# A change to a kernel

A Trainium2 kernel in raw Bass for eight cores. Each change is traced through the code before it is run; then its result is given, and at the end why.

## The inputs

From the reference program:

~~~python
D_MODEL = 1024
BATCH = 8
SEQ = 2048
DEPTH = 1
DEC_BATCH = 128
DEC_SEQ = 8
PAST_LEN = 16384
PAGE_SIZE = 128
RET_HEADS = 4
RET_DK = D_MODEL // RET_HEADS
RET_DV = D_MODEL // RET_HEADS
RET_WIDTH = RET_HEADS * RET_DV
RET_CHUNK = 128
ROPE_BASE = 10000.0
CONV_DIM = D_MODEL
CONV_WIDTH = 3
MEM_LEN = 256
MEM_HEADS = 4
MEM_HEAD_DIM = D_MODEL // MEM_HEADS
MEM_WIDTH = MEM_HEADS * MEM_HEAD_DIM
N_BRANCH = 3
EPS = 1e-6
IN_SIZES = (RET_HEADS * RET_DK, RET_HEADS * RET_DK, RET_WIDTH, RET_WIDTH,
            CONV_DIM, CONV_DIM, CONV_DIM, CONV_DIM,
            MEM_WIDTH, MEM_WIDTH, N_BRANCH * D_MODEL)
IN_TOTAL = sum(IN_SIZES)
kernel_name = 'hybrid_retention_shortconv_memxattn_step'
def setup_inputs(seed: int = 0) -> dict:
    key = jax.random.key(seed)
    ks = jax.random.split(key, 24)
    f32 = jnp.float32
    nrm = lambda k, s, sc: jax.random.normal(k, s, f32) * sc
    return {
        'x_prompt': nrm(ks[0], (BATCH, SEQ, D_MODEL), 1.0),
        'x_sample': nrm(ks[1], (DEC_BATCH, DEC_SEQ, D_MODEL), 1.0),
        'state_ret': nrm(ks[2], (DEPTH, DEC_BATCH, RET_HEADS, RET_DK, RET_DV), 0.5),
        'state_conv': nrm(ks[3], (DEPTH, DEC_BATCH, CONV_WIDTH - 1, CONV_DIM), 1.0),
        'cache_mem_k': nrm(ks[4], (DEPTH, DEC_BATCH, MEM_LEN, MEM_HEADS, MEM_HEAD_DIM), 1.0),
        'cache_mem_v': nrm(ks[5], (DEPTH, DEC_BATCH, MEM_LEN, MEM_HEADS, MEM_HEAD_DIM), 1.0),
        'mem_prompt': nrm(ks[6], (BATCH, MEM_LEN, D_MODEL), 1.0),
        'norm_g': 1.0 + nrm(ks[7], (DEPTH, D_MODEL), 0.02),
        'w_in': nrm(ks[8], (DEPTH, D_MODEL, IN_TOTAL), D_MODEL ** -0.5),
        'b_gate': nrm(ks[9], (DEPTH, N_BRANCH * D_MODEL), 0.02),
        'ret_norm_g': 1.0 + nrm(ks[10], (DEPTH, RET_HEADS, RET_DV), 0.02),
        'conv_w': nrm(ks[11], (DEPTH, CONV_WIDTH, CONV_DIM), CONV_WIDTH ** -0.5),
        'conv_b': nrm(ks[12], (DEPTH, CONV_DIM), 0.02),
        'w_ret_o': nrm(ks[13], (DEPTH, RET_WIDTH, D_MODEL), RET_WIDTH ** -0.5),
        'w_conv_o': nrm(ks[14], (DEPTH, CONV_DIM, D_MODEL), CONV_DIM ** -0.5),
        'w_mem_o': nrm(ks[15], (DEPTH, MEM_WIDTH, D_MODEL), MEM_WIDTH ** -0.5),
        'w_out': nrm(ks[16], (DEPTH, D_MODEL, D_MODEL), D_MODEL ** -0.5),
        'mem_norm_g': 1.0 + nrm(ks[17], (DEPTH, D_MODEL), 0.02),
        'w_mem_kv': nrm(ks[18], (DEPTH, D_MODEL, 2 * MEM_WIDTH), D_MODEL ** -0.5),
        'final_norm_g': 1.0 + nrm(ks[19], (D_MODEL,), 0.02),
    }
~~~

## The kernel

This version passes the check below. Parts that the changes do not touch are left out, as marked.

~~~python
import contextlib
import numpy as np
import concourse.bass as bass
import concourse.mybir as mybir
from concourse.bass_utils import run_bass_kernel_spmd
F32 = mybir.dt.float32
BF16 = mybir.dt.bfloat16
AF = mybir.ActivationFunctionType
ALU = mybir.AluOpType
AX = mybir.AxisListType
NCORES = 8
D = 1024
# ... lines 13 to 16 left out
NT = LP + NS
# ... lines 18 to 21 left out
GROUPS = [(0, 512), (512, 512), (1024, 512), (1536, 512), (2048, 128)]
COMPUTE = ('pe', 'act', 'dve', 'pool')
ENGS = ('pe', 'act', 'dve', 'pool', 'sp')
class Buf:
    __slots__ = ('name', 'last_w', 'reads', 'excl')
    def __init__(self, name='', excl=False):
        self.name = name
        self.last_w = None
        self.reads = []
        self.excl = excl
class Op:
    __slots__ = ('eng', 'idx', 'fn', 'waits', 'signal', 'sem', 'val', 'is_dma', 'signo', 'tag')
# ... lines 34 to 36 left out
        self.fn = fn
# ... lines 38 to 51 left out
class Plan:
# ... lines 53 to 60 left out
    def _dep(self, ev, d, kind):
        if d is ev:
            return
        if d.is_dma:
# ... lines 65 to 69 left out
            ev.waits.append((d.sem, need))
# ... lines 71 to 78 left out
        ev.waits.append(d)
    def op(self, eng, fn, reads=(), writes=(), dma_sem=None, is_out=False):
        reads = _flat(reads)
        writes = _flat(writes)
        st = self.streams[eng]
        ev = Op(eng, len(st), fn, dma_sem is not None)
# ... lines 85 to 113 left out
        if dma_sem is not None:
# ... lines 115 to 118 left out
            if is_out:
                self.out_sems.add(dma_sem)
        st.append(ev)
        return ev
    def emit(self, nc):
# ... lines 124 to 130 left out
        with contextlib.ExitStack() as es:
            esem = {e: es.enter_context(nc.semaphore('c_' + e)) for e in COMPUTE}
# ... lines 133 to 223 left out
def build_nc(stop=99, dbg=0):
    consts, CDX, CDS = _consts()
# ... lines 226 to 243 left out
    nrp = dout("nrp", [4, 256, 256]); nrs = dout("nrs", [32, 128, 1024])
    ncp = dout("ncp", [2, D]); ncs = dout("ncs", [NB * 2, D])
    nmk = dout("nmk", [D, 256]); nmv = dout("nmv", [256, D])
    P = Plan()
    with contextlib.ExitStack() as es:
# ... lines 249 to 252 left out
        hT = sb("hT", [128, 8, NT], BF16)
        ob = sb("ob", [128, 8, NT], BF16)
        mgd = sb("mgd", [128, 8, NT], BF16)
        B_hTa = Buf('hTa'); B_hTb = Buf('hTb'); B_hT = [B_hTa, B_hTb]
        B_ob = [[Buf('ob') for _ in GROUPS] for _ in range(8)]
# ... lines 258 to 275 left out
        psf = [psb("psf%d" % i, [128, 512], F32) for i in range(6)]
        psh = [psb("psh%d" % i, [128, 1024], BF16) for i in range(2)]
        B_psf = [Buf('psf%d' % i, True) for i in range(6)]
        B_psh = [Buf('psh%d' % i, True) for i in range(2)]
        free_f = list(range(6))
        free_h = list(range(2))
        def falloc():
            return free_f.pop(0)
        def ffree(i):
            free_f.append(i)
# ... lines 286 to 302 left out
        hbt = sb("hbt", [128, 2 * D], BF16)
        hb = [hbt[:, i * D:(i + 1) * D] for i in range(2)]
        B_hb = [Buf('hb0'), Buf('hb1')]
# ... lines 306 to 312 left out
        stgt = sb("stgt", [128, D])
        stg = [stgt[:, i * 512:(i + 1) * 512] for i in range(2)]
        B_stg = [Buf('stg0'), Buf('stg1')]
        NTF = 4
        tf = [sb("tf%d" % i, [128, 512])[:] for i in range(NTF)]
        B_tf = [Buf('tf%d' % i) for i in range(NTF)]
# ... lines 319 to 327 left out
        NTH = 4
        th_ = [sb("th%d" % i, [128, 1024], BF16) for i in range(NTH)]
        B_th = [Buf('th%d' % i) for i in range(NTH)]
        th_i = [0]
        def tha():
            i = th_i[0] % NTH
            th_i[0] += 1
            return i
        def sl(g):
            return slice(GROUPS[g][0], GROUPS[g][0] + GROUPS[g][1])
        def ld(dst, src, sem, extra=()):
            P.op('sp', lambda e: e.dma_start(out=dst, in_=src), writes=[B_c] + list(extra), dma_sem=sem)
# ... lines 340 to 359 left out
        def wissue(upto, after=()):
# ... lines 361 to 373 left out
        def wdone():
            wstate['done'] += 1
            wissue(wstate['done'] + NSLOT)
        wstate['done'] = 0
        wissue(1)
        def mm(out, lhsT, rhs, start, stop, reads, wbuf):
            P.op('pe', lambda e: e.matmul(out, lhsT=lhsT, rhs=rhs, start=start, stop=stop), reads=reads, writes=[wbuf])
# ... lines 381 to 410 left out
        P.op('sp', lambda e: e.dma_start(out=gaux[:], in_=norm_g.partition_broadcast(128)), writes=[B_gaux], dma_sem='gaux')
        P.tag = 'p2'
        for i in range(4):
            _v, _b = arF.view(i * 1024, 1024); xbuf.append(_v); B_x.append(_b)
            _v, _b = arH.view(i * 1024, 1024); hb.append(_v); B_hb.append(_b)
# ... lines 416 to 420 left out
                P.op('sp', lambda e, t=t, xi=xi: e.dma_start(out=xbuf[xi][:], in_=xtile_src(t)),
                     writes=[B_x[xi]], dma_sem='x%d' % xi)
# ... lines 423 to 426 left out
        wissue(NSLOT, after=B_hT)
        def project_items(bidx, first, hook=None):
            for j in range(4):
                W, BW = wget()
                for c2 in range(2):
                    fc = j * 2 + c2
                    for g in range(5):
# ... lines 434 to 443 left out
                        ti = tfa()
# ... lines 445 to 469 left out
        def pull(it, n):
            for _ in range(n):
                if next(it, None) is None:
                    return
# ... lines 474 to 478 left out
        _v, BL_scT = arF.view(0, 256); scT = _v.rearrange("p (c r) -> p c r", c=8)
        sctm, BL_sctm = arF.view(256, 1024, parts=32)
        pre = []; B_pre = []
        for i in range(2):
            _v, _b = arF.view(1280 + i * 768, 514); pre.append(_v); B_pre.append(_b)
        _v, BL_preS = arF.view(2816, 160); preS = _v.rearrange("p (b r) -> p b r", r=10)
        nct = []; B_nct = []
        for _off in (3072, 256):
            _v, _b = arF.view(_off, 1024, parts=16); nct.append(_v); B_nct.append(_b)
        P.op('sp', lambda e: e.dma_start(out=sctm[:], in_=sconv), writes=BL_sctm, dma_sem='sctm')
# ... lines 489 to 497 left out
        for i in range(2):
            _v, _b = arH.view(i * 2048, 2048); memx.append(_v.bitcast(F32)); B_memx.append(_b)
            _v, _b = arH.view(4096 + i * 1024, 1024); memb.append(_v); B_memb.append(_b)
        _v, BL_memT = arH.view(6144, 2048); memT = _v.rearrange("p (k m) -> p k m", k=8)
        def mem_norm(t):
            if t == 0:
                P.op('sp', lambda e: e.dma_start(out=gaux[:], in_=mem_norm_g.partition_broadcast(128)), writes=[B_gaux], dma_sem='gaux')
# ... lines 505 to 524 left out
        for c in range(8):
# ... lines 526 to 529 left out
            for g in range(5):
# ... lines 531 to 539 left out
                if g < 4:
                    pi = g % 2
# ... lines 542 to 602 left out
        for hf in range(2):
            P.op('sp', lambda e, hf=hf: e.dma_start(out=ncp[:, hf * 512:(hf + 1) * 512], in_=stg[hf][0:2, :]), reads=[B_stg[hf]],
                 dma_sem='o_stg%d' % hf, is_out=True)
        for t2_ in range(2):
            P.op('sp', lambda e, t2_=t2_: e.dma_start(out=ncs.rearrange("(b t) d -> t b d", t=2)[t2_], in_=nct[t2_]), reads=B_nct[t2_],
                 dma_sem='o_nc%d' % t2_, is_out=True)
        if stop < 4:
            P.disabled = True
        _v, BL_KT = arF.view(0, 1024); KT = _v.bitcast(BF16).rearrange("p (k m) -> p k m", k=8)
        _v, BL_Vp = arF.view(1024, 1024); Vp = _v.bitcast(BF16).rearrange("p (t d) -> p t d", t=2)
        _v, BL_gs = arF.view(2048, 256); gs = _v
        _v, BL_Ps = arF.view(2304, 128); Ps = _v.bitcast(BF16)
        _v, BL_os = arF.view(2560, 128); osb = _v.bitcast(BF16)
        P.op('pool', lambda e: e.memset(qms[:], 0.0), writes=[B_mx])
        P.op('pool', lambda e: e.memset(pms[:], 0.0), writes=[B_qx])
# ... lines 618 to 624 stand in the diff
                G = kv_next[0]
# ... lines 626 to 632 stand in the diff
            W, BW = wget()
            if j < 2:
                for cp in range(2):
                    fi = falloc()
                    for c2 in range(2):
                        c = cp * 2 + c2
                        for k in range(8):
                            mm(psf[fi][:, c2 * 256:c2 * 256 + 256], W[:, k, c * 128:(c + 1) * 128], memT[:, k, :],
# ... lines 641 to 647 left out
                    P.op('sp', lambda e, ch=ch, cp=cp: e.dma_start(
                        out=nmk[ch * 128:(ch + 2) * 128, :].rearrange("(c p) m -> p c m", p=128),
                        in_=stg[cp][:].rearrange("p (c m) -> p c m", c=2)), reads=[B_stg[cp]], dma_sem='o_stg%d' % cp, is_out=True)
            else:
                for t in range(2):
# ... lines 653 to 658 left out
                    ffree(fi)
                    dst = nmv[t * 128:(t + 1) * 128, (j - 2) * 512:(j - 1) * 512]
                    P.op('sp', lambda e, dst=dst, t=t: e.dma_start(out=dst, in_=stg[t][:]), reads=[B_stg[t]],
                         dma_sem='o_stg%d' % t, is_out=True)
            wdone()
            kv_fill((1, 2, 3, 4)[j])
        project_branch(1, True, hook=mem_kv)
# ... lines 666 to 673 stand in the diff
        nm_s = ssb[:, 48:49]; rd_s = ssb[:, 49:50]
        def diag(t, half):
            a = t[:, half * 512:(half + 1) * 512]
            return bass.AP(tensor=a.tensor, offset=a.offset, ap=[a.ap[0], [128, 4], [40, 4], [1, 8]])
        def four(a):
            return a.rearrange("p (j r t) -> p j r t", j=4, r=4)
# ... lines 680 to 684 left out
        def proj_q(h, g):
            W, BW = mem_w(h)
            qi = tha()
            for dch in range(2):
                fi = falloc()
                for k in range(8):
                    mm(psf[fi][:], W[:, k, dch * 128:(dch + 1) * 128], hT[:, k, sl(g)], k == 0, k == 7, [B_hT, BW], B_psf[fi])
                P.op('act', lambda e, fi=fi, dch=dch: e.activation(out=th_[qi][:, dch * 512:dch * 512 + 512], in_=psf[fi][:], func=AF.Copy, scale=1.0 / 16),
                     reads=[B_psf[fi]], writes=[B_th[qi]])
                ffree(fi)
            return qi
        def proj_g(h, g, ech):
            W, BW = mem_w(h)
            ti = tfa()
            fi = falloc()
            for k in range(8):
                mm(psf[fi][:], W[:, k, 256 + ech * 128:256 + (ech + 1) * 128], hT[:, k, sl(g)], k == 0, k == 7, [B_hT, BW], B_psf[fi])
            P.op('act', lambda e: e.activation(out=tf[ti], in_=psf[fi][:], func=AF.Tanh, scale=0.5),
                 reads=[B_psf[fi]], writes=[B_tf[ti]])
            P.op('dve', lambda e: e.scalar_tensor_tensor(out=tf[ti], in0=tf[ti], scalar=1.0, in1=psf[fi][:], op0=ALU.add, op1=ALU.mult),
                 reads=[B_psf[fi], B_tf[ti]], writes=[B_tf[ti]])
            ffree(fi)
            return ti
        def samp_proj(h):
# ... lines 709 to 719 left out
            for k in range(8):
                mm(psf[f2][:, 0:256], hT[:, k, LP:NT], W[:, k, 256:512], k == 0, k == 7, [B_hT, BW], B_psf[f2])
            P.op('act', lambda e: e.activation(out=gs, in_=psf[f2][:, 0:256], func=AF.Tanh, scale=0.5), reads=[B_psf[f2]], writes=BL_gs)
            P.op('dve', lambda e: e.scalar_tensor_tensor(out=gs, in0=gs, scalar=1.0, in1=psf[f2][:, 0:256], op0=ALU.add, op1=ALU.mult),
                 reads=[B_psf[f2], BL_gs], writes=BL_gs)
            ffree(f2)
        sacc = [None]
        def samp_quad(h, L):
# ... lines 728 to 735 stand in the diff
            src, Bs = (qms, B_mx) if L < 4 else (pms, B_qx)
            for ch in range(2):
                for j in range(4):
                    mm(psf[f][32 * j:32 * j + 32, 0:256], src[:, ch * 512 + (4 * j + s) * 32:ch * 512 + (4 * j + s) * 32 + 32], kvr[ri][:, j, ch, :],
                       s == 0 and ch == 0, s == 3 and ch == 1, [Bs] + B_kvr[ri], B_psf[f])
        def samp_soft(h):
            f = sacc[0]
            P.op('dve', lambda e: e.tensor_reduce(out=nm_s, in_=psf[f][:, 0:256], axis=AX.X, op=ALU.max, negate=True),
                 reads=[B_psf[f]], writes=[B_sst])
            P.op('act', lambda e: e.activation(out=Ps, in_=psf[f][:, 0:256], func=AF.Exp, bias=nm_s, scale=1.0, accum_out=rd_s),
                 reads=[B_psf[f], B_sst], writes=BL_Ps + [B_sst])
            ffree(f)
            P.op('dve', lambda e: e.reciprocal(out=rd_s, in_=rd_s), reads=[B_sst], writes=[B_sst])
            P.op('dve', lambda e: e.tensor_scalar(out=Ps, in0=Ps, scalar1=rd_s, scalar2=0.5, op0=ALU.mult, op1=ALU.mult),
                 reads=[BL_Ps, B_sst], writes=BL_Ps)
        def samp_pt(h):
            hi = halloc()
            for mch in range(2):
                tr(psh[hi][:, mch * 128:(mch + 1) * 128], Ps[:, mch * 128:(mch + 1) * 128], idb[:], BL_Ps, B_psh[hi])
            for mch in range(2):
                P.op('dve', lambda e, mch=mch: e.tensor_copy(out=diag(pms, mch), in_=four(psh[hi][:, mch * 128:(mch + 1) * 128])),
                     reads=[B_psh[hi]], writes=[B_qx])
            hfree(hi)
        def samp_out(h):
            f = sacc[0]
            P.op('dve', lambda e: e.tensor_tensor(out=osb, in0=psf[f][:, 0:256], in1=gs, op=ALU.mult),
                 reads=[B_psf[f]] + BL_gs, writes=BL_os)
            ffree(f)
        def samp_fin(h):
            hi = halloc()
            for ech in range(2):
                tr(psh[hi][:, ech * 128:(ech + 1) * 128], osb[:, ech * 128:(ech + 1) * 128], idb[:], BL_os, B_psh[hi])
# ... lines 768 to 783 stand in the diff
            for c in range(4):
                for dch in range(2):
# ... lines 786 to 848 stand in the diff
        tf_n[0] = NTF
        B_pr = [[B_gaux], B_x[1], B_stg, B_hb]
        pr = [gaux[:], xbuf[1][:], stgt[:], hbt[:].bitcast(F32)]
        pr_next = [0]
        def s_load(upto):
            while pr_next[0] < min(upto, 32):
# ... lines 855 to 862 stand in the diff
        csb = []; B_csb = []
        for i in range(2):
            _v, _b = arF.view(512 + i * 1024, 1024); csb.append(_v); B_csb.append(_b)
        _v, BL_kdm = arF.view(2560, 512); kdm = _v.bitcast(BF16).rearrange("p (r d) -> p r d", r=4)
        csS, BL_csS = arF.view(3072, 256)
        gsS, BL_gsS = arF.view(3328, 256)
        _v, BL_vtmS = arF.view(3584, 128); vtmS = _v.bitcast(BF16)
        _v, BL_onS = arF.view(3712, 128); onS = _v.bitcast(BF16)
        maskSf, BL_maskSf = arF.view(3840, 128)
        _v, BL_stmS = arF.view(3968, 64); stmS = _v.bitcast(BF16)
# ... lines 873 to 877 left out
        P.op('sp', lambda e: e.dma_start(out=rmd, in_=c_rmd), writes=BL_rmd, dma_sem='hc')
        P.op('sp', lambda e: e.dma_start(out=kdecX, in_=c_kdecX), writes=BL_kdecX, dma_sem='hc')
        P.op('sp', lambda e: e.dma_start(out=csS[:, 0:128], in_=c_cos[:, LP:NT]), writes=BL_csS, dma_sem='csS')
        P.op('sp', lambda e: e.dma_start(out=csS[:, 128:256], in_=c_sin[:, LP:NT]), writes=BL_csS, dma_sem='csS')
        gsg1 = xbuf[0][:].rearrange("p (c e) -> p c e", c=4)
        B_gsg1 = B_x[0]
        _v, BL_Sqb = arH.view(0, 2048); Sqf = _v; Sqb = _v.rearrange("p (j c e) -> p j c e", j=4, c=2)
        Sbf = []; B_Sbf = []; stmX = []; B_stmX = []
        for i in range(2):
            _v, _b = arH.view(2048 + i * 512, 512); Sbf.append(_v.rearrange("p (c e) -> p c e", c=2)); B_Sbf.append(_b)
            _v, _b = arH.view(3072 + i * 768, 768); stmX.append(_v); B_stmX.append(_b)
        _v, BL_kdt = arH.view(4608, 1024); kdt1 = _v.rearrange("p (c e) -> p c e", c=4)
        _v, B_vtm1 = arH.view(5632, 1024); vtm1 = _v.rearrange("p (c e) -> p c e", c=4)
        _v, B_onb1 = arH.view(6656, 1024); onb1 = _v.rearrange("p (c e) -> p c e", c=4)
# ... lines 892 to 894 left out
        def ret_w(h):
            if h not in wret:
                wret[h] = wget() + wget()
            return wret[h]
        def tables(h):
            P.op('sp', lambda e: e.dma_start(out=maskX, in_=c_maskX[h]), writes=[B_mq], dma_sem='hc')
            P.op('sp', lambda e: e.dma_start(out=qdecX, in_=c_qdecX[h].partition_broadcast(128)), writes=[B_mq], dma_sem='hc')
        def load_cs(i):
            g = i % 4
            P.op('sp', lambda e: e.dma_start(out=csb[i % 2][:, 0:512], in_=c_cos[:, sl(g)]), writes=B_csb[i % 2], dma_sem='cs%d' % (i % 2))
            P.op('sp', lambda e: e.dma_start(out=csb[i % 2][:, 512:1024], in_=c_sin[:, sl(g)]), writes=B_csb[i % 2], dma_sem='cs%d' % (i % 2))
        def proj_rot(h, off, rs, n, cs, Bcs, lo, hi_, Bdst):
            WA, BWA, WB, BWB = ret_w(h)
            fps = [falloc(), falloc()]
            for dch in range(2):
                for k in range(8):
                    mm(psf[fps[dch]][:, 0:n], WA[:, k, off + dch * 128:off + (dch + 1) * 128], hT[:, k, rs],
                       k == 0, k == 7, [B_hT, BWA], B_psf[fps[dch]])
# ... lines 913 to 919 stand in the diff
                    P.op('pool', lambda e: e.tensor_tensor(out=lo, in0=tf[b1][:, 0:n], in1=tf[b2][:, 0:n], op=ALU.subtract),
                         reads=[B_tf[b1], B_tf[b2]], writes=[Bdst])
            ffree(fps[0]); ffree(fps[1])
            P.op('pool', lambda e: e.tensor_tensor(out=hi_, in0=tf[a1][:, 0:n], in1=tf[a2][:, 0:n], op=ALU.add),
                 reads=[B_tf[a1], B_tf[a2]], writes=[Bdst])
        def prot(i, off):
            h, g = i // 4, i % 4
            d = tha()
            proj_rot(h, off, sl(g), 512, csb[i % 2], B_csb[i % 2], th_[d][:, 0:512], th_[d][:, 512:1024], B_th[d])
            return d
        foS = [None]
        def samp_a(h):
            P.tag = 'ret_s'
            WA, BWA, WB, BWB = ret_w(h)
            P.op('sp', lambda e: e.dma_start(out=maskSf, in_=c_maskSf[h]), writes=BL_maskSf, dma_sem='hc3')
            proj_rot(h, 0, slice(LP, NT), 128, csS, BL_csS, qS[:, 0:128], qS[:, 128:256], BL_qS)
            proj_rot(h, 256, slice(LP, NT), 128, csS, BL_csS, kS[:, 0:128], kS[:, 128:256], BL_kS)
            fv = falloc()
# ... lines 938 to 948 left out
        def samp_b(h):
# ... lines 950 to 958 left out
            fs = falloc()
# ... lines 960 to 965 left out
        def s_cast(h, s_):
            for pp in range(2):
                n = (h * 4 + s_) * 2 + pp
                P.op('act', lambda e, pp=pp, n=n: e.copy(out=Sqf[:, pp * 1024:(pp + 1) * 1024], in_=pr[n % 4]),
                     reads=B_pr[n % 4], writes=BL_Sqb[pp * 4:(pp + 1) * 4])
        def s_out(h, s_):
            P.tag = 'ret_s'
            if s_ == 0:
                foS[0] = falloc()
                mm(psf[foS[0]][:, 0:256], stmS, vtmS, True, True, [BL_stmS, BL_vtmS], B_psf[foS[0]])
            f = foS[0]
            for dch in range(2):
                for j in range(4):
                    P.op('pe', lambda e, dch=dch, j=j: e.matmul(
                        psf[f][32 * j:32 * j + 32, 0:256], lhsT=qms[:, dch * 512 + (4 * j + s_) * 32:dch * 512 + (4 * j + s_) * 32 + 32],
                        rhs=Sqb[:, j, dch, :], start=False, stop=True, skip_group_check=True),
                        reads=[B_mx, BL_Sqb], writes=[B_psf[f]])
        def s_upd(h, s_, pp):
# ... lines 984 to 997 left out
            P.op('sp', lambda e: e.dma_start(out=nrs[n], in_=pr[n % 4]), reads=B_pr[n % 4], dma_sem='o_nrs%d' % (n % 4), is_out=True)
        def rms_rows(views, bufs, n, outs, Bo):
            st = stat(); st2 = stat()
            for c in range(n):
                P.op('act', lambda e, c=c: e.activation(out=outs[c], in_=views[c], func=AF.Square, accum_out=ssb[:, st * 4 + c:st * 4 + c + 1]),
                     reads=[bufs[c]], writes=[Bo, B_st[st]])
            P.op('dve', lambda e: e.tensor_scalar(out=ssb[:, st2 * 4:st2 * 4 + n], in0=ssb[:, st * 4:st * 4 + n], scalar1=1.0 / 256, scalar2=EPS,
                                                  op0=ALU.mult, op1=ALU.add), reads=[B_st[st]], writes=[B_st[st2]])
            P.op('pool', lambda e: e.tensor_tensor(out=ssb[:, st2 * 4:st2 * 4 + n], in0=ssb[:, st2 * 4:st2 * 4 + n], in1=mhalf[:, 0:n], op=ALU.pow),
                 reads=[B_st[st2]] + RC, writes=[B_st[st2]])
            return ssb[:, st2 * 4:st2 * 4 + n], B_st[st2]
        def samp_c(h):
# ... lines 1010 to 1018 stand in the diff
            for ech in range(2):
                tr(psh[hi][:, ech * 128:(ech + 1) * 128], onS[:, ech * 128:(ech + 1) * 128], idb[:], BL_onS, B_psh[hi])
            for ech in range(2):
                P.op('act', lambda e, ech=ech: e.activation(out=ob[:, h * 2 + ech, LP:NT], in_=psh[hi][:, ech * 128:(ech + 1) * 128], func=AF.Copy,
                                                            scale=gretT[:, h * 2 + ech:h * 2 + ech + 1]),
                     reads=[B_psh[hi]] + RC, writes=[B_ob[h * 2 + ech][4]])
            hfree(hi)
        def tail(i):
            h, g = i // 4, i % 4
            hi = halloc()
            for ech in range(2):
                for c in range(4):
                    tr(psh[hi][:, ech * 512 + c * 128:ech * 512 + (c + 1) * 128], onb1[:, c, ech * 128:(ech + 1) * 128],
                       idb[:], B_onb1, B_psh[hi])
            for ech in range(2):
                P.op('act', lambda e, ech=ech: e.activation(out=ob[:, h * 2 + ech, sl(g)], in_=psh[hi][:, ech * 512:(ech + 1) * 512], func=AF.Copy,
# ... lines 1035 to 1103 stand in the diff
                for dch in range(2):
                    mm(psf[fs][:, 0:256], th_[ki][:, dch * 512 + t0:dch * 512 + t0 + 128],
                       th_[qi][:, dch * 512 + t0:dch * 512 + t0 + 256], dch == 0, dch == 1, [B_th[ki], B_th[qi]], B_psf[fs])
                for dch in range(2):
# ... lines 1108 to 1191 stand in the diff
        tail(15)
        if stop < 8:
            P.disabled = True
        pull(projR, 99)
        if stop < 9:
            P.disabled = True
        tf_n[0] = NTF
        P.op('sp', lambda e: e.dma_start(out=gaux[:], in_=final_norm_g.partition_broadcast(128)), writes=[B_gaux], dma_sem='gaux')
# ... lines 1200 to 1202 left out
        P.tag = 'final'
        def xload(t):
            if t < NTILE:
                P.op('sp', lambda e, t=t: e.dma_start(out=xbuf[t % NXR][:], in_=xtile_src(t)), writes=[B_x[t % NXR]], dma_sem='x%d' % (t % NXR))
        for t in range(4):
            xload(t)
        for t in range(NTILE):
# ... lines 1210 to 1230 left out
            P.op('sp', lambda e, dst=dst, xi=xi: e.dma_start(out=dst, in_=xbuf[xi][:]), reads=[B_x[xi]],
                 dma_sem='o_x%d' % xi, is_out=True)
# ... lines 1233 to 1280 left out
~~~

## The check

Each version is built for the chip and then run in the instruction-level simulator with its race detector on. The run must end, and the outputs must be finite and agree with the reference within bounds. A version can fail by a data race, a semaphore race, a deadlock, NaN or inf, wrong values, a read of memory that it has not written, or a refusal by the build. The simulator fills memory that was never written with NaN and refuses most reads of bytes that still belong to an earlier tile.

## Change 1, to the kernel above

~~~diff
--- before.py
+++ after.py
@@ -618,7 +618,11 @@
         kvr = []; kvf = []; B_kvr = []
         for i in range(4):
             _v, _b = arH.view(i * 2048, 2048)
-            kvf.append(_v); kvr.append(_v.rearrange("p (j c m) -> p j c m", j=4, c=2)); B_kvr.append(_b)
+            kvf.append(_v); B_kvr.append(_b)
+        kvf.append(hbt[:]); B_kvr.append(B_hb)
+        kvf.append(stgt[:].bitcast(BF16)); B_kvr.append(B_stg)
+        kvr = [v.rearrange("p (j c m) -> p j c m", j=4, c=2) for v in kvf]
+        NKV = len(kvf)
         kv_next = [0]
         def kv_fill(upto):
             while kv_next[0] < min(upto, 32):
@@ -626,7 +630,7 @@
                 kv_next[0] += 1
                 hh, L = G // 8, G % 8
                 src = (cmk if L < 4 else cmv)[hh, L % 4]
-                ri = G % 4
+                ri = G % NKV
                 P.op('pool', lambda e, ri=ri, src=src: e.dma_start(out=kvf[ri], in_=src), writes=B_kvr[ri], dma_sem='kv%d' % ri)
         def mem_kv(j):
             P.tag = 'p1'
@@ -666,8 +670,8 @@
         if stop < 5:
             P.disabled = True
         tf_n[0] = NTF + 4
-        B_nm = [Buf('nm0'), Buf('nm1')]
-        B_rd = [Buf('rd0'), Buf('rd1')]
+        B_nm = [[Buf('nm') for _ in range(2)] for _ in range(2)]
+        B_rd = [[Buf('rd') for _ in range(2)] for _ in range(2)]
         nmv_ = [ssb[:, 32 + i * 8:36 + i * 8] for i in range(2)]
         rdv_ = [ssb[:, 36 + i * 8:40 + i * 8] for i in range(2)]
         B_sst = Buf('sst')
@@ -728,8 +732,8 @@
             P.tag = 'mem_s'
             s = L % 4
             G = h * 8 + L
-            ri = G % 4
-            kv_fill(G + 4)
+            ri = G % NKV
+            kv_fill(G + NKV)
             if s == 0:
                 sacc[0] = falloc()
             f = sacc[0]
@@ -768,16 +772,9 @@
             P.op('act', lambda e: e.copy(out=ob[:, h * 2:h * 2 + 2, LP:NT], in_=psh[hi][:, 0:256].rearrange("p (c t) -> p c t", c=2)),
                  reads=[B_psh[hi]], writes=[B_ob[h * 2][4], B_ob[h * 2 + 1][4]])
             hfree(hi)
-        qi = proj_q(0, 0)
-        gi = [proj_g(0, 0, 0), proj_g(0, 0, 1)]
-        for i in range(16):
+        def scores(i, qi):
             h, g = i // 4, i % 4
             P.tag = 'mem'
-            if g == 0:
-                samp_proj(h)
-                if h > 0:
-                    samp_fin(h - 1)
-                P.tag = 'mem'
             fs = [falloc(), falloc()]
             sx = i % 2
             pi = tha()
@@ -786,63 +783,92 @@
                     mm(psf[fs[c // 2]][:, (c % 2) * 256:(c % 2) * 256 + 256], th_[qi][:, dch * 512 + c * 128:dch * 512 + c * 128 + 128],
                        KT[:, h * 2 + dch, :], dch == 0, dch == 1, BL_KT + [B_th[qi]], B_psf[fs[c // 2]])
             for hf in range(2):
-                P.op('dve', lambda e, hf=hf, f=fs[hf], sx=sx: e.tensor_reduce(
+                P.op('dve', lambda e, hf=hf, f=fs[hf]: e.tensor_reduce(
                     out=nmv_[sx][:, hf * 2:hf * 2 + 2], in_=psf[f][:].rearrange("p (c m) -> p c m", c=2), axis=AX.X, op=ALU.max, negate=True),
-                    reads=[B_psf[fs[hf]]], writes=[B_nm[sx]])
+                    reads=[B_psf[fs[hf]]], writes=[B_nm[sx][hf]])
                 for c in (hf * 2, hf * 2 + 1):
-                    P.op('act', lambda e, c=c, f=fs[hf], pi=pi, sx=sx: e.activation(
+                    P.op('act', lambda e, c=c, f=fs[hf]: e.activation(
                         out=th_[pi][:, c * 256:(c + 1) * 256], in_=psf[f][:, (c % 2) * 256:(c % 2) * 256 + 256], func=AF.Exp,
                         bias=nmv_[sx][:, c:c + 1], scale=1.0, accum_out=rdv_[sx][:, c:c + 1]),
-                        reads=[B_psf[fs[hf]], B_nm[sx]], writes=[B_th[pi], B_rd[sx]])
+                        reads=[B_psf[fs[hf]], B_nm[sx][hf]], writes=[B_th[pi], B_rd[sx][hf]])
                 ffree(fs[hf])
-            P.op('dve', lambda e, sx=sx: e.reciprocal(out=rdv_[sx], in_=rdv_[sx]), reads=[B_rd[sx]], writes=[B_rd[sx]])
-            for c in range(4):
-                P.op('dve', lambda e, c=c, pi=pi, sx=sx: e.tensor_scalar(
-                    out=th_[pi][:, c * 256:(c + 1) * 256], in0=th_[pi][:, c * 256:(c + 1) * 256], scalar1=rdv_[sx][:, c:c + 1], scalar2=0.5,
-                    op0=ALU.mult, op1=ALU.mult), reads=[B_th[pi], B_rd[sx]], writes=[B_th[pi]])
-            last = i == 15
-            if not last:
-                hn, gn = (i + 1) // 4, (i + 1) % 4
-                qn = proj_q(hn, gn)
-                gn_ = [proj_g(hn, gn, 0)]
-            if g == 2:
-                samp_pt(h)
-            if last:
-                samp_quad(h, 6)
+            for hf in range(2):
+                P.op('dve', lambda e, hf=hf: e.reciprocal(out=rdv_[sx][:, hf * 2:hf * 2 + 2], in_=rdv_[sx][:, hf * 2:hf * 2 + 2]),
+                     reads=[B_rd[sx][hf]], writes=[B_rd[sx][hf]])
+                for c in (hf * 2, hf * 2 + 1):
+                    P.op('dve', lambda e, c=c: e.tensor_scalar(
+                        out=th_[pi][:, c * 256:(c + 1) * 256], in0=th_[pi][:, c * 256:(c + 1) * 256], scalar1=rdv_[sx][:, c:c + 1], scalar2=0.5,
+                        op0=ALU.mult, op1=ALU.mult), reads=[B_th[pi], B_rd[sx][hf]], writes=[B_th[pi]])
+            return pi
+        def p_trans(pi):
+            P.tag = 'mem'
             hi = halloc()
             pti = tha()
-            P.tag = 'mem'
             for mch in range(2):
                 for c in range(4):
                     tr(psh[hi][:, mch * 512 + c * 128:mch * 512 + (c + 1) * 128], th_[pi][:, c * 256 + mch * 128:c * 256 + (mch + 1) * 128],
                        idb[:], [B_th[pi]], B_psh[hi])
-            P.op('dve', lambda e, hi=hi, pti=pti: e.tensor_copy(out=th_[pti][:], in_=psh[hi][:]), reads=[B_psh[hi]], writes=[B_th[pti]])
+            P.op('dve', lambda e: e.tensor_copy(out=th_[pti][:], in_=psh[hi][:]), reads=[B_psh[hi]], writes=[B_th[pti]])
             hfree(hi)
+            return pti
+        def pv(i, pti, gi):
+            h, g = i // 4, i % 4
+            P.tag = 'mem'
+            for ech in range(2):
+                fo = falloc()
+                for mch in range(2):
+                    mm(psf[fo][:], Vp[:, mch, h * 256 + ech * 128:h * 256 + (ech + 1) * 128],
+                       th_[pti][:, mch * 512:mch * 512 + 512], mch == 0, mch == 1, BL_Vp + [B_th[pti]], B_psf[fo])
+                P.op('dve', lambda e, ech=ech, fo=fo: e.tensor_tensor(
+                    out=ob[:, h * 2 + ech, sl(g)], in0=psf[fo][:], in1=tf[gi[ech]], op=ALU.mult),
+                    reads=[B_psf[fo], B_tf[gi[ech]]], writes=[B_ob[h * 2 + ech][g]])
+                ffree(fo)
+        def samp_step(i):
+            h, g = i // 4, i % 4
+            samp_quad(h, 2 * g)
+            samp_quad(h, 2 * g + 1)
+            if g == 1:
+                samp_soft(h)
+            if g == 3:
+                samp_out(h)
+        kv_fill(NKV)
+        P.tag = 'mem'
+        qi = proj_q(0, 0)
+        gcur = [proj_g(0, 0, 0), proj_g(0, 0, 1)]
+        pi = scores(0, qi)
+        pti = None
+        gprev = None
+        for i in range(16):
+            h, g = i // 4, i % 4
+            if i > 0:
+                samp_step(i - 1)
+                pv(i - 1, pti, gprev)
+            if g == 0:
+                samp_proj(h)
+                if h > 0:
+                    samp_fin(h - 1)
+            last = i == 15
+            P.tag = 'mem'
             if not last:
-                gn_.append(proj_g(hn, gn, 1))
+                hn, gn = (i + 1) // 4, (i + 1) % 4
+                qn = proj_q(hn, gn)
+                gnx = [proj_g(hn, gn, 0)]
+            else:
+                projM = project_items(2, False)
+                pull(projM, 2)
+            pti = p_trans(pi)
+            if not last:
+                gnx.append(proj_g(hn, gn, 1))
                 if gn == 3:
                     wdone()
-                samp_quad(h, 2 * g)
-                samp_quad(h, 2 * g + 1)
-                if g == 1:
-                    samp_soft(h)
+                if g == 2:
+                    samp_pt(h)
+                pi = scores(i + 1, qn)
+                gprev, gcur = gcur, gnx
             else:
-                samp_quad(h, 7)
-            if g == 3:
-                samp_out(h)
-            P.tag = 'mem'
-            fo = [falloc(), falloc()]
-            for ech in range(2):
-                for mch in range(2):
-                    mm(psf[fo[ech]][:], Vp[:, mch, h * 256 + ech * 128:h * 256 + (ech + 1) * 128],
-                       th_[pti][:, mch * 512:mch * 512 + 512], mch == 0, mch == 1, BL_Vp + [B_th[pti]], B_psf[fo[ech]])
-                P.op('dve', lambda e, ech=ech, ti=gi[ech], fo=fo, h=h, g=g: e.tensor_tensor(
-                    out=ob[:, h * 2 + ech, sl(g)], in0=psf[fo[ech]][:], in1=tf[ti], op=ALU.mult),
-                    reads=[B_psf[fo[ech]], B_tf[gi[ech]]], writes=[B_ob[h * 2 + ech][g]])
-                ffree(fo[ech])
-            if not last:
-                qi = qn
-                gi = gn_
+                pull(projM, 1)
+        samp_step(15)
+        pv(15, pti, gcur)
         samp_fin(3)
         if stop < 6:
             P.disabled = True
@@ -855,8 +881,7 @@
                 n = pr_next[0]
                 pr_next[0] += 1
                 P.op('sp', lambda e, n=n: e.dma_start(out=pr[n % 4], in_=sret[n]), writes=B_pr[n % 4], dma_sem='ss%d' % (n % 4))
-        projM = project_items(2, False)
-        pull(projM, 10)
+        pull(projM, 7)
         s_load(4)
         pull(projM, 26)
         _v, BL_S32 = arF.view(0, 512); S32 = _v
@@ -913,7 +938,7 @@
             co = cs[:, 0:n]; si = cs[:, n:2 * n]
             p1 = psf[fps[0]][:, 0:n]; p2 = psf[fps[1]][:, 0:n]
             b1 = tfa(); b2 = tfa(); a1 = tfa(); a2 = tfa()
-            for (t, p_, f, c_) in ((b1, p1, 0, co), (b2, p2, 1, si), (a1, p1, 0, si), (a2, p2, 1, co)):
+            for (t, p_, f, c_) in ((b1, p1, 0, co), (a1, p1, 0, si), (b2, p2, 1, si), (a2, p2, 1, co)):
                 P.op('dve', lambda e, t=t, p_=p_, c_=c_: e.tensor_tensor(out=tf[t][:, 0:n], in0=p_, in1=c_, op=ALU.mult),
                      reads=[B_psf[fps[f]], Bcs], writes=[B_tf[t]])
                 if t == b2:
@@ -1010,9 +1035,11 @@
             P.tag = 'ret_s'
             f = foS[0]
             rs_, Brs = rms_rows([psf[f][:, 0:256]], [B_psf[f]], 1, [onS], BL_onS)
-            P.op('dve', lambda e: e.scalar_tensor_tensor(out=onS, in0=psf[f][:, 0:256], scalar=rs_, in1=gsS, op0=ALU.mult, op1=ALU.mult),
-                 reads=[B_psf[f], Brs, BL_gsS], writes=BL_onS)
-            ffree(f)
+            def fin():
+                P.op('dve', lambda e: e.scalar_tensor_tensor(out=onS, in0=psf[f][:, 0:256], scalar=rs_, in1=gsS, op0=ALU.mult, op1=ALU.mult),
+                     reads=[B_psf[f], Brs, BL_gsS], writes=BL_onS)
+                ffree(f)
+            return fin
         def samp_d(h):
             P.tag = 'ret_s'
             hi = halloc()
@@ -1035,69 +1062,39 @@
                                                             scale=gretT[:, h * 2 + ech:h * 2 + ech + 1]),
                      reads=[B_psh[hi]] + RC, writes=[B_ob[h * 2 + ech][g]])
             hfree(hi)
-        load_cs(0)
-        tables(0)
-        P.tag = 'ret'
-        qi = prot(0, 0)
-        samp_a(0)
-        pull(projM, 99)
-        load_cs(1)
-        projR = None
-        for i in range(16):
-            h, g = i // 4, i % 4
-            WA, BWA, WB, BWB = ret_w(h)
-            P.tag = 'ret'
-            s_cast(h, g)
-            ki = prot(i, 256)
-            qdi = tha()
+        def qdec(qi, qdi):
             for dch in range(2):
-                P.op('pool', lambda e, dch=dch, qi=qi, qdi=qdi: e.tensor_tensor(
+                P.op('pool', lambda e, dch=dch: e.tensor_tensor(
                     out=th_[qdi][:, dch * 512:(dch + 1) * 512].rearrange("p (c i) -> p c i", c=2),
                     in0=th_[qi][:, dch * 512:(dch + 1) * 512].rearrange("p (c i) -> p c i", c=2),
                     in1=qdecX.unsqueeze(1).to_broadcast([128, 2, RC2]), op=ALU.mult),
                     reads=[B_th[qi], B_mq], writes=[B_th[qdi]])
-            if g == 0 and h > 0:
-                samp_a(h)
-                P.tag = 'ret'
-            fv = [falloc(), falloc()]
-            for c in range(4):
+        def vg_half(WB, BWB, g, w0, hf):
+            f = falloc()
+            for cb in range(2):
+                c = hf * 2 + cb
                 for k in range(8):
-                    mm(psf[fv[c // 2]][:, (c % 2) * 256:(c % 2) * 256 + 256], hT[:, k, g * 512 + c * 128:g * 512 + (c + 1) * 128],
-                       WB[:, k, 0:256], k == 0, k == 7, [B_hT, BWB], B_psf[fv[c // 2]])
-            for hf in range(2):
-                P.op('act', lambda e, hf=hf, f=fv[hf]: e.copy(
-                    out=vtm1[:, hf * 2:hf * 2 + 2, :].rearrange("p c e -> p (c e)"), in_=psf[f][:]),
-                    reads=[B_psf[fv[hf]]], writes=B_vtm1)
-                ffree(fv[hf])
-            fg_ = [falloc(), falloc()]
-            for c in range(4):
-                for k in range(8):
-                    mm(psf[fg_[c // 2]][:, (c % 2) * 256:(c % 2) * 256 + 256], hT[:, k, g * 512 + c * 128:g * 512 + (c + 1) * 128],
-                       WB[:, k, 256:512], k == 0, k == 7, [B_hT, BWB], B_psf[fg_[c // 2]])
-            for hf in range(2):
-                P.op('act', lambda e, f=fg_[hf], hf=hf: e.activation(
-                    out=gsg1[:, hf * 2:hf * 2 + 2, :].rearrange("p c e -> p (c e)"), in_=psf[f][:], func=AF.Silu),
-                    reads=[B_psf[fg_[hf]]], writes=B_gsg1)
-                ffree(fg_[hf])
-            if g == 3:
-                wdone()
-                wdone()
-            if g == 0:
-                if h > 0:
-                    samp_d(h - 1)
-                samp_b(h)
-                P.tag = 'ret'
+                    mm(psf[f][:, cb * 256:cb * 256 + 256], hT[:, k, g * 512 + c * 128:g * 512 + (c + 1) * 128],
+                       WB[:, k, w0:w0 + 256], k == 0, k == 7, [B_hT, BWB], B_psf[f])
+            if w0 == 0:
+                P.op('act', lambda e: e.copy(out=vtm1[:, hf * 2:hf * 2 + 2, :].rearrange("p c e -> p (c e)"), in_=psf[f][:]),
+                     reads=[B_psf[f]], writes=B_vtm1)
+            else:
+                P.op('act', lambda e: e.activation(out=gsg1[:, hf * 2:hf * 2 + 2, :].rearrange("p c e -> p (c e)"), in_=psf[f][:], func=AF.Silu),
+                     reads=[B_psf[f]], writes=B_gsg1)
+            ffree(f)
+        def k_trans(ki, h):
             hi = halloc()
             for c in range(4):
                 for dch in range(2):
                     tr(psh[hi][:, c * 256 + dch * 128:c * 256 + (dch + 1) * 128],
                        th_[ki][:, dch * 512 + c * 128:dch * 512 + (c + 1) * 128], idb[:], [B_th[ki]], B_psh[hi])
             for c in range(4):
-                P.op('act', lambda e, hi=hi, h=h, c=c: e.activation(
+                P.op('act', lambda e, c=c: e.activation(
                     out=kdt1[:, c, :], in_=psh[hi][:, c * 256:(c + 1) * 256], func=AF.Copy, scale=kdecX[:, h * 2 + c % 2:h * 2 + c % 2 + 1]),
                     reads=[B_psh[hi]] + BL_kdecX, writes=BL_kdt)
             hfree(hi)
-            sx = i % 2
+        def r_scores(ki, qi, sx):
             for cc in range(2):
                 fs = falloc()
                 t0 = cc * 256
@@ -1108,84 +1105,126 @@
                     mm(psf[fs][:, 256:384], th_[ki][:, dch * 512 + t0 + 128:dch * 512 + t0 + 256],
                        th_[qi][:, dch * 512 + t0 + 128:dch * 512 + t0 + 256], dch == 0, dch == 1, [B_th[ki], B_th[qi]], B_psf[fs])
                 for (o_, nn) in ((0, 256), (256, 128)):
-                    P.op('dve', lambda e, fs=fs, sx=sx, cc=cc, o_=o_, nn=nn: e.tensor_tensor(
+                    P.op('dve', lambda e, fs=fs, cc=cc, o_=o_, nn=nn: e.tensor_tensor(
                         out=stmX[sx][:, cc * 384 + o_:cc * 384 + o_ + nn], in0=psf[fs][:, o_:o_ + nn], in1=maskX[:, 0:nn], op=ALU.mult),
                         reads=[B_psf[fs], B_mq], writes=B_stmX[sx])
                 ffree(fs)
-            s_load((h * 4 + g) * 2 + 4)
-            s_out(h, g)
-            s_upd(h, g, 0)
+        def kv_state(h, n):
+            cc = n % 2
+            fkv = falloc()
+            for dch in range(2):
+                for jb in range(2):
+                    c = cc * 2 + jb
+                    mm(psf[fkv][:, dch * 256:dch * 256 + 256], kdt1[:, c, dch * 128:(dch + 1) * 128], vtm1[:, c, :],
+                       jb == 0, jb == 1, [BL_kdt, B_vtm1], B_psf[fkv])
+            if n > 0:
+                P.op('dve', lambda e: e.scalar_tensor_tensor(out=S32, in0=S32, scalar=CDX[h], in1=psf[fkv][:], op0=ALU.mult, op1=ALU.add),
+                     reads=[B_psf[fkv], BL_S32], writes=[BL_S32])
+            else:
+                P.op('dve', lambda e: e.tensor_copy(out=S32, in_=psf[fkv][:]), reads=[B_psf[fkv]], writes=[BL_S32])
+            ffree(fkv)
+        def kv_cast(h, n):
+            if n < 7:
+                P.op('act', lambda e: e.copy(out=Sbf[(n + 1) % 2].rearrange("p c e -> p (c e)"), in_=S32),
+                     reads=[BL_S32], writes=[B_Sbf[(n + 1) % 2]])
+            else:
+                P.op('sp', lambda e: e.dma_start(out=nrp[h].rearrange("(c p) e -> p c e", p=128), in_=S32.rearrange("p (c e) -> p c e", c=2)),
+                     reads=[BL_S32], dma_sem='o_nrp', is_out=True)
+        def o_chunk(n, qdi, sx):
+            cc = n % 2
+            f = falloc()
+            for cb in range(2):
+                c = cc * 2 + cb
+                oview = psf[f][:, cb * 256:cb * 256 + 256]
+                nmm = cb + 1 + (2 if n > 0 else 0)
+                im = 0
+                for jb in range(cb + 1):
+                    o_ = cc * 384 + (256 if jb == 1 else cb * 128)
+                    mm(oview, stmX[sx][:, o_:o_ + 128], vtm1[:, cc * 2 + jb, :], im == 0, im == nmm - 1, [B_stmX[sx], B_vtm1], B_psf[f])
+                    im += 1
+                if n > 0:
+                    for dch in range(2):
+                        mm(oview, th_[qdi][:, dch * 512 + c * 128:dch * 512 + c * 128 + 128], Sbf[n % 2][:, dch, :], False, im == nmm - 1,
+                           [B_th[qdi], B_Sbf[n % 2]], B_psf[f])
+                        im += 1
+            return f
+        def o_norm(fo):
+            ov = [psf[fo[c // 2]][:, (c % 2) * 256:(c % 2) * 256 + 256] for c in range(4)]
+            rs_, Brs = rms_rows(ov, [B_psf[fo[c // 2]] for c in range(4)], 4, [onb1[:, c, :] for c in range(4)], B_onb1)
+            def fin():
+                for c in range(4):
+                    P.op('dve', lambda e, c=c: e.scalar_tensor_tensor(
+                        out=onb1[:, c, :], in0=ov[c], scalar=rs_[:, c:c + 1], in1=gsg1[:, c, :],
+                        op0=ALU.mult, op1=ALU.mult), reads=[B_psf[fo[c // 2]], Brs, B_gsg1], writes=B_onb1)
+                ffree(fo[0]); ffree(fo[1])
+            return fin
+        load_cs(0)
+        tables(0)
+        P.tag = 'ret'
+        qi = prot(0, 0)
+        samp_a(0)
+        pull(projM, 99)
+        load_cs(1)
+        projR = None
+        fins = []
+        for i in range(16):
+            h, g = i // 4, i % 4
+            WA, BWA, WB, BWB = ret_w(h)
+            P.tag = 'ret'
+            ki = prot(i, 256)
+            for fn in fins:
+                fn()
+            fins = []
+            qdi = tha()
+            qdec(qi, qdi)
+            if g == 0 and h > 0:
+                samp_a(h)
+                P.tag = 'ret'
+            vg_half(WB, BWB, g, 0, 0)
+            vg_half(WB, BWB, g, 0, 1)
+            vg_half(WB, BWB, g, 256, 0)
+            k_trans(ki, h)
+            vg_half(WB, BWB, g, 256, 1)
+            if g == 3:
+                wdone()
+                wdone()
+            sx = i % 2
+            r_scores(ki, qi, sx)
+            if g == 0:
+                if h > 0:
+                    samp_d(h - 1)
+                samp_b(h)
+                P.tag = 'ret'
+            if i > 0:
+                tail(i - 1)
+            if g == 3 and h < 3:
+                tables(h + 1)
+            kv_state(h, 2 * g)
+            kv_cast(h, 2 * g)
             if i < 15:
-                if i + 2 < 16:
-                    load_cs(i + 2)
-                P.tag = 'ret'
                 qn = prot(i + 1, 0)
             else:
                 projR = project_items(0, False)
                 pull(projR, 1)
-            if g == 3 and h < 3:
-                tables(h + 1)
-            if i > 0:
-                P.tag = 'ret'
-                tail(i - 1)
+            s_cast(h, g)
+            kv_state(h, 2 * g + 1)
+            s_out(h, g)
+            s_upd(h, g, 0)
             s_upd(h, g, 1)
+            if i + 2 < 16:
+                load_cs(i + 2)
+            s_load((h * 4 + g) * 2 + 6)
             P.tag = 'ret'
-            fo = [None, None]
-            def kv_state(cc, h=h, g=g):
-                n = g * 2 + cc
-                fkv = falloc()
-                for dch in range(2):
-                    for jb in range(2):
-                        c = cc * 2 + jb
-                        mm(psf[fkv][:, dch * 256:dch * 256 + 256], kdt1[:, c, dch * 128:(dch + 1) * 128], vtm1[:, c, :],
-                           jb == 0, jb == 1, [BL_kdt, B_vtm1], B_psf[fkv])
-                if n > 0:
-                    P.op('dve', lambda e: e.scalar_tensor_tensor(out=S32, in0=S32, scalar=CDX[h], in1=psf[fkv][:], op0=ALU.mult, op1=ALU.add),
-                         reads=[B_psf[fkv], BL_S32], writes=[BL_S32])
-                else:
-                    P.op('dve', lambda e: e.tensor_copy(out=S32, in_=psf[fkv][:]), reads=[B_psf[fkv]], writes=[BL_S32])
-                ffree(fkv)
-                if n < 7:
-                    P.op('act', lambda e: e.copy(out=Sbf[(n + 1) % 2].rearrange("p c e -> p (c e)"), in_=S32),
-                         reads=[BL_S32], writes=[B_Sbf[(n + 1) % 2]])
-                else:
-                    P.op('sp', lambda e: e.dma_start(out=nrp[h].rearrange("(c p) e -> p c e", p=128), in_=S32.rearrange("p (c e) -> p c e", c=2)),
-                         reads=[BL_S32], dma_sem='o_nrp', is_out=True)
-            def o_chunk(cc, g=g):
-                n = g * 2 + cc
-                fo[cc] = falloc()
-                for cb in range(2):
-                    c = cc * 2 + cb
-                    oview = psf[fo[cc]][:, cb * 256:cb * 256 + 256]
-                    nmm = cb + 1 + (2 if n > 0 else 0)
-                    im = 0
-                    for jb in range(cb + 1):
-                        o_ = cc * 384 + (256 if jb == 1 else cb * 128)
-                        mm(oview, stmX[sx][:, o_:o_ + 128], vtm1[:, cc * 2 + jb, :], im == 0, im == nmm - 1, [B_stmX[sx], B_vtm1], B_psf[fo[cc]])
-                        im += 1
-                    if n > 0:
-                        for dch in range(2):
-                            mm(oview, th_[qdi][:, dch * 512 + c * 128:dch * 512 + c * 128 + 128], Sbf[n % 2][:, dch, :], False, im == nmm - 1,
-                               [B_th[qdi], B_Sbf[n % 2]], B_psf[fo[cc]])
-                            im += 1
-            f0 = None
-            kv_state(0)
-            o_chunk(0)
-            kv_state(1)
-            if i == 15:
-                pull(projR, 1)
-            o_chunk(1)
-            ov = [psf[fo[c // 2]][:, (c % 2) * 256:(c % 2) * 256 + 256] for c in range(4)]
-            rs_, Brs = rms_rows(ov, [B_psf[fo[c // 2]] for c in range(4)], 4, [onb1[:, c, :] for c in range(4)], B_onb1)
-            for c in range(4):
-                P.op('dve', lambda e, c=c, rs_=rs_, ov=ov: e.scalar_tensor_tensor(
-                    out=onb1[:, c, :], in0=ov[c], scalar=rs_[:, c:c + 1], in1=gsg1[:, c, :],
-                    op0=ALU.mult, op1=ALU.mult), reads=[B_psf[fo[c // 2]], Brs, B_gsg1], writes=B_onb1)
-            ffree(fo[0]); ffree(fo[1])
+            fo = [o_chunk(2 * g, qdi, sx), o_chunk(2 * g + 1, qdi, sx)]
+            kv_cast(h, 2 * g + 1)
+            fins.append(o_norm(fo))
             if g == 3:
-                samp_c(h)
+                fins.append(samp_c(h))
             if i < 15:
                 qi = qn
+        pull(projR, 1)
+        for fn in fins:
+            fn()
         pull(projR, 1)
         samp_d(3)
         P.tag = 'ret'
~~~

### Trace

1. Hunks in the diff's order.
- The `kvr` ring grows from 4 to 6: `hbt[:]` and `stgt[:].bitcast(BF16)` join, with `B_hb` and `B_stg`; `NKV` replaces 4 in `ri` and `kv_fill`. New semaphores are `kv4` and `kv5`.
- `B_nm`/`B_rd` are split per half.
- The memory loop is recut into `scores`, `p_trans`, `pv`, `samp_step`, with `pv` and `samp_step` one trip late; `projM` starts at i=15 and the later pull drops from 10 to 7.
- `proj_rot` swaps the order of a1 and b2.
- `samp_c` and `o_norm` return a delayed `fin`.
- The retention loop is recut: `s_cast`, `s_out`, `s_upd`, `s_load`, `tail`, `tables`, `samp_b` and `load_cs` move, and `kv_cast` is split from `kv_state`.

2. Ring shapes. `hbt` is [128, 2·1024] BF16, so 2048 elements. `stgt` is [128, 1024] made without a dtype and paired with F32 uses, so its bitcast gives 2048 BF16. Both fit "p (j c m)" with j=4, c=2, m=256. These are SBUF APs for a pool DMA and a PE moving operand, both legal.

3. Is a ring slot refilled before it is read? `samp_quad` calls `kv_fill(G + NKV)` before its matmuls. The newest fill is index G+5, in slot (G+5)%6 = (G-1)%6, last read by quad G-1. G=0: `kv_fill(6)` does nothing, since `kv_fill(NKV)` ran. G=1: fill 6 goes to slot 0, read by quad 0. G=31: capped at 32. The hooks fill only indices 0 to 3, while `stg` is still in use by `mem_kv`; indices 4 and 5 come after `project_branch(1, True, hook=mem_kv)`. The `nmk`/`nmv` output DMAs name `B_stg` in reads, so the fill of slot 5 is ordered behind them.

4. `B_hb` had `B_hb.append(_b)` in p2, so it also carries arH buffers for 0..4095. Does that harm slots 0 and 1? A fill of slot 4 becomes the last writer of those buffers, after waiting for kv0 and kv1 on the pool stream. A PE reader of slot 0 then waits for kv4, which was issued only after kv0 landed. That is extra order, never less. All dependencies point back in program order, so no cycle arises.

5. `th_` with four slots. q0=0, pi0=1. Trip 0: qn=2, pti=3, `scores(1)` takes pi=0. Trip 1: `pv(0, pti=3)` reads first; qn=1, pti=2 (q1 in slot 2 was spent in `scores(1)`), pi=3. Trip 2: `pv(1, 2)`; qn=0, pti=1, pi=2. Three per trip, and each slot retaken has had its last reader. Trip 15: p_trans only, then `pv(15, pti, gcur)`. Whether lines 709 to 719 take a slot is left out.

6. Gates. At the end of trip i `gprev, gcur = gcur, gnx`, so trip i+1's `pv(i, pti, gprev)` gets gate i. Trip 14 leaves gprev=g14, gcur=g15; trip 15 uses both correctly. `tf_n` is 8. After g15's two slots only three `projM` items run before `pv(15)`; six more allocations are safe. Line 443 shows one; the rest of the item is left out.

7. Early `projM`. Items run g innermost, and item g needs all heads of `ob` for that group. At i=15 the first two need groups 0 and 1, written by pv(12) and pv(13). The third needs group 2, written by pv(14) at the start of trip 15. Group 3 and the sample group come with the pull of 7, after `pv(15)` and `samp_fin(3)`. 2+1+7=10. The last head's `wdone()` comes at i=14 (gn=3), before this `wget`.

8. Sample chain. Trip 4h: `samp_step(4h-1)` reads `gs` of h-1 in `samp_out`, then `samp_proj(h)` overwrites it, then `samp_fin(h-1)`. Trip 4h+2: quads 2 and 3, `samp_soft`, then `samp_pt(h)` at g=2. Trip 4h+3: quads 4 and 5 read `pms`. The order is right for h=3 too: g=2 is i=14, not last.

9. PSUM banks. Memory: `sacc` one, scores two, pv one at a time. Retention at the start of a trip: fo two, foS at most one, `proj_rot` two, so five of six; then the fins free. After trip 15, three held leave three for a `projR` item, whose count is left out. psh is held one at a time.

10. Statistics columns. `o_norm` takes two `stat()` slots, then `samp_c` two, before either `fin` reads `rs_`. A ring of fewer than three would overwrite an `rs_` still to be read. `stat` is left out; `nmv_` starts at column 32, leaving columns 0 to 31, eight groups of four.

11. Closures. Lambdas run at emit, but each helper call has its own `pi`, `hi`, `pti`, `fo`, `f`; loop variables are bound as defaults. `fo` in the loop is a fresh list passed to `o_norm`. No late binding bites.

12. `fin` against overwrites. The fins run before `samp_a` and before `vg_half(..., 256, ...)` rewrites `gsg1`; `tail(i-1)` reads `onb1` after them, and `o_norm(i)` rewrites it later still. `samp_d(h-1)` follows too.

13. State. n=2g: `kv_cast` writes Sbf[1] before `kv_state(2g+1)` changes S32. `o_chunk(2g)` reads Sbf[0] from the previous trip, `o_chunk(2g+1)` reads Sbf[1], and then `kv_cast(2g+1)` writes Sbf[0]. At n=7 S32 goes to `nrp`, and the next head's copy is ordered by `BL_S32`. For n=0 `nmm` omits the state terms.

14. `pr`. `s_load(4)` gives n=0..3. Trip i casts 2i and 2i+1, then `s_out`, both `s_upd`, then `s_load(2i+6)` loads 2i+4 and 2i+5 into the slots just released. Trip 15 caps at 32. `s_cast` precedes the in-place update.

15. Tables and tf. `tables(h+1)` follows `qdec` and `r_scores` of g=3; the next `qdec` is in the next trip. `load_cs(i+2)` follows `prot(i,256)`. In `proj_rot` b1, b2, a1, a2 take four distinct slots, and the pool subtraction still follows both b writes.

16. th_ in retention: q=0, k=1, qd=2, qn=3; next k=0, qd=1, qn=2. Slot 2 (qd) was last read in `o_chunk` of the trip before. `projR` pulls: groups 0, 1, 2 need tails 12, 13, 14, all issued by then.

17. Weighing: no fault follows from the printed lines. The riskiest new access is the delayed read of `psf`, `gsg1` and `rs_` in `fin`, closed by `for fn in fins: fn()` ahead of every rewriter; the unseen `stat` ring is the remainder. The forecast is a pass.

Verdict before the run: it passes the check (chance of passing: 85 in 100).

### Result

The version passed the check. It also gave the right result on a Trainium2 chip.

## Why change 1 passed

A near version failed with a data race:

~~~text
PsumBankConflict: PSUM bank conflict (core 0): DVE READ(psf5) and the earlier PE WRITE(psf5) both use PSUM bank 5, partitions 0-31, and nothing orders them: the earlier instruction is PE instruction #4201 and engine DVE is only synchronized with PE instructions through #4197.
Prior Instruction I-4911 :  PE Matmult out=[dt.float32@psf5_set+256:[[512, 128], [1, 128]]] in=[dt.bfloat16@th0_set+896:[[1024, 128], [1, 128]], dt.bfloat16@th1_set+896:[[1024, 128], [1, 128]]] start_tensor_calc=False stop_tensor_calc=True tile_size=(128, 128) tile_position=(0, 0)  update:S[c_pe]++1
[cut]
~~~

From that version to this one:

~~~diff
--- before.py
+++ after.py
@@ -1106,5 +1106,5 @@
                        th_[qi][:, dch * 512 + t0 + 128:dch * 512 + t0 + 256], dch == 0, dch == 1, [B_th[ki], B_th[qi]], B_psf[fs])
                 for (o_, nn) in ((0, 256), (256, 128)):
-                    P.op('dve', lambda e, o_=o_, nn=nn: e.tensor_tensor(
+                    P.op('dve', lambda e, fs=fs, cc=cc, o_=o_, nn=nn: e.tensor_tensor(
                         out=stmX[sx][:, cc * 384 + o_:cc * 384 + o_ + nn], in0=psf[fs][:, o_:o_ + nn], in1=maskX[:, 0:nn], op=ALU.mult),
                         reads=[B_psf[fs], B_mq], writes=B_stmX[sx])
@@ -1206,5 +1206,5 @@
             else:
                 projR = project_items(0, False)
-                pull(projR, 2)
+                pull(projR, 1)
             s_cast(h, g)
             kv_state(h, 2 * g + 1)
~~~

The change turns the score code into `r_scores(ki, qi, sx)`. Its lambdas run only when the plan is emitted, after `for cc in range(2)` has ended. `sx` may be left unbound because it is a parameter, fixed for each call. `fs` and `cc` change inside the call, so `lambda e, fs=fs, cc=cc, o_=o_, nn=nn` must bind them. The waits, by contrast, come from `reads=[B_psf[fs], B_mq]`, which is evaluated while the plan is built.

The near version bound only `o_` and `nn`. Its cc=0 op therefore waited for the first bank's matmuls but read the bank of cc=1. The message fits: the PE write starts at psf5+256 and its th0 operand at 896 = 512 + 256 + 128, which is dch=1, t0=256, the last matmul of cc=1. Each cc issues four matmuls, and DVE is synchronized only through #4197, four before #4201. That the DVE reader is the cc=0 op is likely; the message does not print it.

The rule that two engines may not touch one PSUM bank and quadrant unordered comes from the message and the Trainium skill's PSUM page. Late binding comes from the code. The kernel before the change bound `fs=fs, sx=sx, cc=cc`. The matmul that the message prints is not one of the items of the diff's other hunk, `pull(projR, 2)` to `pull(projR, 1)`. The near version on a chip: not run.

The trace in hindsight. The forecast was right. Step 11 decided it: "loop variables are bound as defaults" holds for the printed lambdas, but its list of names omits `fs` and `cc` of `r_scores`, the pair that mattered, and step 17 ranked the delayed `fin` as riskiest instead.

Step 6 is false in "Line 443 shows one": the printed `ti = tfa()` stands just after the omitted block that ends at 443.

Steps 5, 6, 7, 9, 10 and 14 rested partly on left-out code: the first part of `samp_proj`, the rest of a project item, `stat` and the body of `s_upd`. Step 4 assumed how the planner records a write. The pass shows that none of these broke the simulated run, and the chip run gave the right result.

To carry over. When inline loop code becomes a helper whose lambdas run later, check for each lambda which names are fixed per call and which change in a loop inside the helper; the latter need default binding, or to be evaluated at once by passing the operand as an argument, as with `mm`. `reads` and `writes` are evaluated at once, so with a late-bound name the lambda can use another slice, or another buffer than the one they guard.
